# A change to a kernel

A Trainium2 kernel in raw Bass. Each change is traced through the code before it is run; then its result is given, and at the end why.

## The inputs

From the reference program:

~~~python
D_MODEL = 1024
BATCH = 1
SEQ = 512
DEPTH = 2
N_MEM = 256
BLOCK_Q = 128
MIX_WIDTH = D_MODEL
MEM_WIDTH = D_MODEL // 4
MAIN_WIDTH = MIX_WIDTH - MEM_WIDTH
MEM_HEADS = 4
MEM_DIM = MEM_WIDTH // MEM_HEADS
MLA_V = 64
MLA_HEADS = MAIN_WIDTH // MLA_V
MLA_NOPE = 64
MLA_ROPE = 32
MLA_QK = MLA_NOPE + MLA_ROPE
Q_LORA = 384
KV_LORA = 256
ROPE_THETA = 10000.0
MAX_POS_OFFSET = 4096
FOX_DIM = 64
FOX_HEADS = MAIN_WIDTH // FOX_DIM
EPS = 1e-6
N_A = (DEPTH + 1) // 2
N_B = DEPTH // 2
A_IN = Q_LORA + KV_LORA + MLA_ROPE + MEM_WIDTH + MIX_WIDTH
B_IN = 3 * MAIN_WIDTH + FOX_HEADS + MEM_WIDTH + MIX_WIDTH
DEPTH_2 = 1
CHUNK = 64
SSD_HEADS = 16
SSD_HEAD_DIM = 64
SSD_INNER = SSD_HEADS * SSD_HEAD_DIM
SSD_GROUPS = 2
SSD_STATE = 128
SSD_CONV = 4
SSD_SCAN_CHUNK = CHUNK
CONV_DIM = SSD_INNER + 2 * SSD_GROUPS * SSD_STATE
SB_HEADS = 16
SB_HEAD_DIM = 64
SB_INNER = SB_HEADS * SB_HEAD_DIM
SB_BLOCK = 128
N_BRANCH = 2
IN_COLS = sum(IN_SIZES)
_drawn_inputs = setup_inputs
def setup_inputs(seed=0):
    out = dict(first_inputs(seed))
    for name, value in second_inputs(seed + 1).items():
        if name != "x":
            out[name + "_2"] = value
    return out
def setup_inputs(seed=0):
    import zlib
    import numpy as np
    out = dict(_drawn_inputs(seed))
    spreads = {}
    factors = {'norm_post': 4.422,
     'mem_norm': 7.424,
     'q_norm_a': 6.038,
     'kv_norm_a': 3.917,
     'b_gate_2': 46.847,
     'conv_b_2': 17.932,
     'd_skip_2': 139.691,
     'norm_pre_2': 4.692,
     'dt_bias_2': 2.819,
     'a_log_2': 3.979,
     'ssd_norm_2': 23.935,
     'norm_post_2': 7.132}
    for name, (base, spread) in spreads.items():
        noise = np.random.default_rng([zlib.crc32(name.encode()), seed]).standard_normal(out[name].shape)
        drawn = base * np.exp(spread * noise) if base else spread * noise
        out[name] = __import__('jax').numpy.asarray(drawn.astype(out[name].dtype))
    for name, factor in factors.items():
        out[name] = (out[name] * factor).astype(out[name].dtype)
    return out
~~~

## The kernel

This version passes the check below. Parts that the changes do not touch are left out, as marked.

~~~python
from contextlib import ExitStack
import numpy as np
import concourse.bass as bass
from concourse import mybir
P = 128
F32 = mybir.dt.float32
I32 = mybir.dt.int32
BF16 = mybir.dt.bfloat16
F32R = mybir.dt.float32r
ALU = mybir.AluOpType
ACT = mybir.ActivationFunctionType
AX = mybir.AxisListType
ds = bass.ds
D = 1024
T = 512
MB = T // P
# ... lines 17 to 19 left out
MEM_W, MAIN_W = D // 4, D - D // 4
HD = 64
MEM_H, A_H, B_H = MEM_W // HD, MAIN_W // HD, MAIN_W // HD
# ... lines 23 to 29 left out
C_H, C_G, C_N, TAPS = 16, 2, 128, 4
# ... lines 31 to 41 left out
        self.sem, self.total = sem, 0
# ... lines 43 to 48 left out
        self.sem, self.base = sem, base
# ... lines 50 to 59 left out
        self.before = before
# ... lines 61 to 70 left out
        self.evac = evac
# ... lines 72 to 98 left out
        self.add = add
# ... lines 100 to 134 left out
class Sweep:
# ... lines 136 to 149 left out
    def item(self, n):
        p, b = self.steps[n // 2]
        X = self.pairs[p]
# ... lines 153 to 162 left out
def build(nc, i, out):
    ctx = ExitStack()
    with ctx:
        def sb(name, shape, dt=F32):
# ... lines 167 to 169 left out
        bank = [ctx.enter_context(nc.psum_tensor(f"bank{n}", [P, 512], F32)) for n in range(8)]
# ... lines 171 to 176 left out
        junk = sb("junk", [P, D])
        row = sb("row", [P, D])
        ident, tri_le, tri_gt, ones = (sb(n, [P, P]) for n in ("ident", "tri_le", "tri_gt", "ones"))
# ... lines 180 to 183 left out
        small = sb("small", [P, 64])
        eps_t = sb("eps_t", [P, 1])
        one_t = sb("one_t", [P, 1])
# ... lines 187 to 200 left out
        def cut(at, *shape):
            assert at + int(np.prod(shape)) <= ARENA, (at, shape)
            return view(arena, at, *shape)
# ... lines 204 to 223 left out
        lat = cut(L0 + 2560 + 4608, MB, LAT)
        memkT, memv = cut(ARENA - 1024, MEMB, N_MEM), cut(ARENA - 512, MEMB, MEM_W)
# ... lines 226 to 236 stand in the diff
        x_in = [cut(11264 + n * 516, 516) for n in range(2)]
        acc = [cut(11264 + 1032 + n * 512, T) for n in range(2)]
        xcT = cut(0, CONVC, T)
# ... lines 240 to 246 left out
        c_dt, c_u, dtA, acs, tot, eacs, etot, eend = (cut(23552 + n * 64, MB, C_H) for n in range(8))
        segD = [cut(24064 + n * 512, MB, P) for n in range(2)]
        att = [cut(25088 + n * 512, MB, P) for n in range(2)]
        off = cut(26112, T)
        a_neg = sb("a_neg", [P, C_H])
# ... lines 252 to 255 left out
        b_gate = cut(L0, 2 * D)
        g_tmp = [cut(L0 + 2048 + n * 512, T) for n in range(4)]
# ... lines 258 to 264 stand in the diff
        params_first = count("params_first")
        params = count("params")
# ... lines 267 to 274 left out
        C = {n: count(n) for n in (
# ... lines 276 to 284 left out
        def project(w, c0, width, n, groups, product, dst, func=ACT.Copy, loop=False, evac=True, first=0):
            rows = w.shape[0] // P
            kp = min(rows, PIECE // width)
            of_chunk = [(r, min(kp, rows - r)) for r in range(0, rows, kp)]
            of_chunk = of_chunk[first:] + of_chunk[:first]
            piece0, before = len(pieces), products[0]
            for c in range(n):
                pieces.extend((width, r) for _, r in of_chunk)
            products[0] += n * groups * len(of_chunk)
            parity = 1 - last_bank[0] if evac else 0
            banks_free = C["evac"].total - last_bank[1] if evac else C["evac"].total
            last_bank[:] = [(parity + n - 1) % 2, groups if evac else 0]
            return Projection(n=n, groups=groups, width=width, pieces=of_chunk, piece0=piece0, before=before,
                              src=None, product=product, dst=dst, func=func, loop=loop, w=w, c0=c0, parity=parity,
                              banks_free=banks_free, evac=C["evac"].take(n * groups) if evac else None)
# ... lines 300 to 309 left out
        def bank_of(S, s, g):
            return bank[4 * ((S.parity + s) % 2) + g]
        def tokens_by(k0=0):
            def product(x, w, kk, g):
# ... lines 314 to 320 stand in the diff
            return place
        def project_sp(sp, S):
            def emit(k, s):
                for j, (r0, r) in enumerate(S.pieces):
                    q = s * len(S.pieces) + j
                    p = S.piece0 + q
                    if p >= RAW or not isinstance(k, int) or k:
                        sp.wait_ge(w_rest.sem, p - RAW + 1 + S.turn * k)
                    src = S.w.rearrange("(k p) n -> p k n", p=P)[:, r0:r0 + r, ds(S.c0 + (2 * k + s) * S.width, S.width)]
                    sp.dma_start(w_raw[p % RAW][:, 0:r * S.width].rearrange("p (k n) -> p k n", k=r),
# ... lines 331 to 340 left out
        def rest(p, size):
            nc.gpsimd.tensor_tensor(w_lo[p % 2][:, 0:size], w_raw[p % RAW][:, 0:size],
                                    w_hi[p % 2][:, 0:size].bitcast(F32), ALU.subtract).then_inc(w_rest.sem, 1)
# ... lines 344 to 348 left out
        def project_pool(pool, S, early=None):
            def emit(k, s):
                for j in range(len(S.pieces)):
                    q = s * len(S.pieces) + j
                    if early and q >= S.turn - 2:
                        early(q - S.turn + 2)
                    size = piece_size(S, k, q + 2)
                    if size:
                        pool.wait_ge(w_high.sem, S.piece0 + q + 3 + S.turn * k)
                        rest(S.piece0 + q + 2, size)
            chunk_turns(pool, S, emit)
        def project_pe(pe, S, acts=None, ready=None):
            if S.banks_free > 0:
                pe.wait_ge(C["evac"].sem, S.banks_free)
            def emit(k, s):
                if S.evac and (s or not isinstance(k, int) or k):
                    pe.wait_ge(*S.evac(S.groups * (s - 1 + 2 * k)))
                for j, (r0, r) in enumerate(S.pieces):
                    q = s * len(S.pieces) + j
                    p = S.piece0 + q
                    pe.wait_ge(w_rest.sem, p + 1 + S.turn * k)
                    if ready and isinstance(k, int) and k == 0 and s == 0:
                        pe.wait_ge(*ready(sum(n for _, n in S.pieces[:j + 1])))
                    wh, wl = (w[p % 2][:, 0:r * S.width].rearrange("p (k n) -> p k n", k=r) for w in (w_hi, w_lo))
                    for g in range(S.groups):
                        if acts and isinstance(k, int) and k == 0 and q == 0:
                            pe.wait_ge(*acts.normed((g + 1) * len(acts.parts)))
                        for kk in range(r):
                            for t, (x, w) in enumerate(((acts_hi, wh), (acts_hi, wl), (acts_lo, wh))):
                                lhs, rhs = S.product(x, w[:, kk, :], r0 + kk, g)
                                mm = nc.tensor.matmul(bank_of(S, s, g)[0:lhs.shape[1], 0:rhs.shape[1]], lhs, rhs,
                                                      start=j + kk + t == 0,
                                                      stop=j == len(S.pieces) - 1 and kk == r - 1 and t == 2)
                        mm.then_inc(C["product"].sem, 1)
            chunk_turns(pe, S, emit)
        def project_act(act, S, take=None, early=None):
            def emit(k, s):
                last = len(S.pieces) - 1
                for j in range(last):
                    split_ahead_act(act, S, k, s * len(S.pieces) + j)
                for g in range(S.groups if S.evac else 0):
                    act.wait_ge(C["product"].sem, S.done(k, s, g))
                    if take:
# ... lines 392 to 398 stand in the diff
            chunk_turns(act, S, emit)
        norm_stages = []
# ... lines 401 to 426 left out
        def norm_act_step(act, N, m, ready=None, rounds=True):
            if m < N.blocks:
                if ready:
                    act.wait_ge(*ready(m))
                for a, (c0, width) in enumerate(N.norms):
# ... lines 432 to 437 left out
                    nc.scalar.activation(N.stat[:, 8 + n:9 + n], N.stat[:, n:n + 1], ACT.Sqrt,
                                         bias=eps_t[:, :], scale=1.0 / width).then_inc(N.root.sem, 1)
            if rounds and m:
                round_act(act, N, m - 1)
        def norm_pe(pe, N, ready=None):
            for m in range(N.blocks):
                if ready:
                    pe.wait_ge(*ready(m))
                for p, (a, c0, n, _, b0) in enumerate(N.parts):
# ... lines 447 to 451 left out
                    for c in range(n):
                        mm = nc.tensor.transpose(bank[b0 + m][:, c * P:(c + 1) * P],
# ... lines 454 to 489 left out
        def post_stage():
            return PostNorm(sq=C["post_sq"].take(2 * MB), sum=C["post_sum"].take(MB),
                         root=C["post_root"].take(MB), out=C["post_out"].take(3 * MB),
                         add=C["post_add"].take(2 * MB))
        AHEAD = 1
        def post_act(act, O, S, before, N=None):
            act.wait_ge(*before)
            for m in range(MB):
# ... lines 498 to 505 left out
                nc.scalar.activation(stat[:, 32 + m:33 + m], stat[:, 32 + m:33 + m], ACT.Sqrt,
                                     bias=eps_t[:, :], scale=1.0 / D).then_inc(O.root.sem, 1)
# ... lines 508 to 565 left out
        def turn_head(pe, A, k, a, which):
            pe.wait_ge(*A.staged(2 * a + which + 1 + 4 * k))
            buf, n = ((q_in, MB), (k_in, A.keys))[which]
            for b in range(n):
                mm = nc.tensor.transpose(bank[which][0:A.width, b * P:(b + 1) * P],
# ... lines 571 to 578 left out
        def attend_pe(pe, A, then=None):
            def turn(k, a, which):
                turn_head(pe, A, k, a, which)
            def score(k, j):
# ... lines 583 to 588 left out
                mm = nc.tensor.matmul(bank[2 + b][:, 0:n], qT[a][0:A.width, b * P:(b + 1) * P],
                                 kT[a][0:A.width, 0:n], start=True, stop=not A.causal)
                if A.causal:
                    mm = nc.tensor.matmul(bank[2 + b][:, n - P:n], ident_b[:, :], later_keys[:, :],
                                          start=False, stop=True)
                mm.then_inc(A.scores.sem, 1)
            def turn_probs(k, j):
# ... lines 596 to 601 left out
                for c in range(n_keys(A, b)):
                    mm = nc.tensor.transpose(bank[6][:, c * P:(c + 1) * P],
                                             probs[b][:, c * P:(c + 1) * P], ident[:, :])
                mm.then_inc(A.probT.sem, 1)
            def values(k, j):
# ... lines 607 to 613 left out
                for c in range(n):
                    mm = nc.tensor.matmul(bank[7][:, 0:HD], probsT[j % 2][:, c * P:(c + 1) * P],
# ... lines 616 to 640 left out
        def attend_act(act, A, then=None):
            def collect(k, a, which):
                collect_head(act, A, k, a, which)
            def emit(k, last):
                for j in range(8):
# ... lines 646 to 650 left out
                    nc.scalar.activation(probs[b][:, 0:n], bank[2 + b][:, 0:n], ACT.Exp,
                                         bias=stat[:, j:j + 1], accum_out=stat[:, 8 + j:9 + j]
# ... lines 653 to 699 left out
        def sweep_pe(pe, A, turn_in, counts):
            steps = len(A.steps)
            def score(s):
# ... lines 703 to 713 left out
                for e in range(2):
                    mm = nc.tensor.matmul(bank[2 + (2 * s + e) % 4][:, 0:n], X.q(e)[:, b * P:(b + 1) * P],
                                          X.k(e)[:, 0:n], start=True, stop=not X.causal)
                for e in range(2) if X.causal else ():
                    mm = nc.tensor.matmul(bank[2 + (2 * s + e) % 4][:, n - P:n], ident_b[:, :], later_keys[:, :],
                                          start=False, stop=True)
                mm.then_inc(A.scored.sem, 1)
            def turn_w(i):
# ... lines 722 to 726 left out
                for c in range(A.item(i)[4]):
                    mm = nc.tensor.transpose(bank[6 + i % 2][:, c * P:(c + 1) * P],
                                             w2[i % 4][:, c * P:(c + 1) * P], ident[:, :])
                mm.then_inc(A.turned.sem, 1)
            def values(p):
                if not 0 <= p < len(A.pairs):
                    return
                X = A.pairs[p]
# ... lines 735 to 737 left out
                for c in range(X.keys):
                    q0 = c * P if X.causal else 0
                    for e in range(2):
                        mm = nc.tensor.matmul(bank[1][e * HD:(e + 1) * HD, q0:T], X.v(c, e), wT2[e][:, c, q0:T],
# ... lines 742 to 826 left out
        def gated_low(dve, A, c):
# ... lines 828 to 830 left out
            nc.vector.tensor_tensor(acts_lo[:, at, :], gateT[:, at, :], acts_hi[:, at, :].bitcast(F32),
                                    ALU.subtract).then_inc(A.low.sem, 1)
# ... lines 833 to 852 left out
        tb = tokens_by()
# ... lines 854 to 870 left out
        def mem_attend(layer):
            return attend_stage(MEM_H, HD, MEMB, False, HD ** -0.5, head_of(q_mem, HD),
                                head_of(memkv[:, layer], HD), rows_of(memkv[:, layer], HD, MEM_W),
                                none, none, MAIN_W)
# ... lines 875 to 877 left out
        pA_out = project(i["w_out"][0], 0, 512, 2, MB, tb, None, evac=False)
        post = [post_stage()]
# ... lines 880 to 890 stand in the diff
        def half(t, e):
            return t[HD * e:HD * e + HD, :]
        def mem_pair(p):
            return Pair(MEMB, False, lambda e: half(q_memT[:, p], e), lambda e: half(memkT[:, p], e),
                        lambda c, e: memv[:, c, (2 * p + e) * HD:(2 * p + e + 1) * HD], B_H // 2 + p)
        def fox_pair(p):
            return Pair(MB, True, lambda e: half(qT2[p % 2], e), lambda e: half(kT2[p % 2], e),
                        lambda c, e: b_v[:, c, (2 * p + e) * HD:(2 * p + e + 1) * HD], p,
                        lambda e: f_rows[:, 2 * p + e, :], (qk_in.sem, 2 * p + 2), (f_in[p].sem, 32))
        MP = MEM_H // 2
        attB = sweep_stage([mem_pair(p) for p in range(MP)] + [fox_pair(p) for p in range(B_H // 2)])
        def fox_sp(sp):
            S = pB_qk
            for q in range(S.n):
                p = S.piece0 + q
                sp.wait_ge(w_rest.sem, p - RAW + 1)
                c0 = q % 2 * MAIN_W + q // 2 * P
                sp.dma_start(w_raw[p % RAW][:, :].rearrange("p (k n) -> p k n", k=KD),
                             S.w.rearrange("(k p) n -> p k n", p=P)[:, :, c0:c0 + P]).then_inc(w_in[p % RAW].sem, 16)
                if q == 0:
# ... lines 911 to 917 stand in the diff
            def turn_in(n):
                for _ in range(n):
                    q, x = done[0] // 24, done[0] % 24
                    p, kk, t = S.piece0 + q, x // 3, x % 3
# ... lines 922 to 927 left out
                    mm = nc.tensor.matmul(bank[0][:, :], w[:, kk * P:(kk + 1) * P], acts[:, kk, :],
                                          start=x == 0, stop=x == 23)
                    if x == 23:
                        mm.then_inc(C["product"].sem, 1)
# ... lines 932 to 968 left out
        def fox_dve(dve):
            def after(s):
                if s == 4 * (MP + B_H // 2 - 1):
                    dve.wait_ge(C["product"].sem, pB_qk.done_after(0, pB_qk.n - 1, 0))
                if s >= 4 * (MP + B_H // 2 - 1) + 2:
                    gated_low(dve, attB, s - 4 * (MP + B_H // 2 - 1) - 2)
# ... lines 975 to 977 left out
        pB_out = project(i["w_out"][1], 0, 512, 2, MB, tb, None, evac=False, first=3)
        post.append(post_stage())
        pre.append(norm_stage(h, MB, whole, whole_parts, G_PRE[2], pB_out, (gain_in.sem, 32)))
# ... lines 981 to 988 stand in the diff
        pre_qkv = norm_stage(h, MB, whole, whole_parts, G_QKV, pC_ssd, (gain_in.sem, 64))
        pC_v = project(wc, Q0 + 2 * D, 512, 2, MB, tb, to_columns(s_v))
        pC_zs = project(wc, ZS0, 256, 4, 2, by_tokens, to_rows(gateT), ACT.Silu)
        pC_qk = project(wc, Q0, P, 2 * C_H // 2, 1, by_tokens, None, evac=False)
        pC_sb = project(i["w_sb_proj_2"][0], 0, 512, 2, MB, tb, to_columns(y_sb))
        pre_gate = norm_stage(h, MB, whole, whole_parts, G_GATE, pC_sb, (gain_in.sem, 80))
        pC_gate = project(wc, G0, 512, 4, MB, tb, None)
        ytM = norm_stage(y_ssd, MB, [], no_norm, None, pC_gate)
        pC_out = project(i["w_out_2"][0], 0, 512, 2, MB, tb, None, evac=False)
        post.append(post_stage())
# ... lines 999 to 1005 stand in the diff
            "g_sig", "g_merge", "g_done")}
        started = {}
        sem = {n: c.sem for n, c in misc.items()}
        def chain(eng, name):
            def link(ins):
                misc[name].total += 1
                ins.then_inc(sem[name], 1)
                eng.wait_ge(sem[name], misc[name].total)
            return link
# ... lines 1015 to 1017 left out
        def ssd_act(act):
            S = pC_x
            def silu(k, n):
                act.wait_ge(sem["conv_acc"], n + 1 + 4 * k)
                nc.scalar.activation(xcT[:, ds(4 * k + n, 1), :].rearrange("p o t -> p (o t)"),
                                     acc[n % 2], ACT.Silu).then_inc(sem["conv_out"], 1)
            def take(k, s, g):
                n = s * S.groups + g
                if reached(k, n, 2):
                    act.wait_ge(sem["conv_acc"], n - 1 + 4 * k)
                nc.scalar.activation(x_in[n % 2][:, TAPS - 1:TAPS - 1 + T], bank_of(S, s, g)[:, :],
                                     ACT.Copy).then_inc(S.evac.sem, 1)
# ... lines 1030 to 1048 stand in the diff
            for g in range(C_G):
                def emit_heads(k, last, g=g):
                    for a in range(2):
                        n = GH * g + a
# ... lines 1053 to 1055 left out
                        nc.scalar.activation(att[a].rearrange("p m l -> p (m l)"), bank[4 + a][:, :],
                                             ACT.Exp).then_inc(sem["ssd_exp"], 1)
                turns(act, GH // 2, emit_heads)
            act.wait_ge(sem["ssd_y"], C_H)
            project_act(act, pC_z)
            norm_act(act, ssd_norm, lambda m: (sem["ssd_gated"], m + 1))
            norm_act(act, pre_qkv, rounds=False)
# ... lines 1063 to 1070 stand in the diff
                    pe.wait_ge(sem["xT_out"], f - 3)
                for c in range(4):
                    src = xcT[:, 4 * (f % 2) + c, f // 2 * P:(f // 2 + 1) * P] if f < 2 * MB else \
# ... lines 1074 to 1080 stand in the diff
                                          xcT[:, XC + C_G + g, m * P:(m + 1) * P], start=True, stop=True)
                mm.then_inc(sem["ssd_sc"], 1)
            pe.wait_ge(sem["ssd_dt"], 2)
            for n, w in enumerate((tri_le, ones, tri_gt)):
                mm = nc.tensor.matmul(bank[2][:, n * 64:(n + 1) * 64], w[:, :],
                                      dtA.rearrange("p m h -> p (m h)"), start=True, stop=True)
            mm.then_inc(sem["sums"], 1)
            pe.wait_ge(sem["xT_out"], XT)
            for g in range(C_G):
# ... lines 1090 to 1096 left out
                def diag(k, a, g=g):
# ... lines 1098 to 1102 left out
                    for m in range(MB):
                        mm = nc.tensor.matmul(bank[6 + b][:, m * HD:(m + 1) * HD], att[b][:, m, :],
                                              c_xdt[:, m, ds((n + 2 * k) * HD, HD)], start=True, stop=True)
                    mm.then_inc(sem["ssd_diag"], 1)
# ... lines 1107 to 1115 left out
            pe.wait_ge(sem["ssd_sc_out"], C_G)
            pe.wait_ge(sem["ssd_ready"], 5)
# ... lines 1118 to 1133 left out
            pe.wait_ge(*pC_z.evac(2 * MB))
            norm_pe(pe, ssd_norm)
            project_pe(pe, pC_ssd, ssd_norm)
            pe.wait_ge(*pC_ssd.evac(2 * MB))
            norm_pe(pe, pre_qkv)
        def ssd_pool(pool, link):
            pool.wait_ge(sem["xT_out"], 2 * MB)
# ... lines 1141 to 1145 left out
            pool.wait_ge(sem["ssd_dt"], 2)
            for g in range(C_G):
                def emit(k, last, g=g):
                    for a in range(2):
# ... lines 1150 to 1152 left out
                        nc.gpsimd.tensor_tensor(
                            segD[a], tri_le[:, :].unsqueeze(1).to_broadcast([P, MB, P]),
                            dtA[:, :, ds(n + 2 * k, 1)].to_broadcast([P, MB, P]),
                            ALU.mult).then_inc(sem["ssd_seg_in"], 1)
# ... lines 1157 to 1162 stand in the diff
                for g in range(S.groups):
                    n = s * S.groups + g
                    src, to, taps = x_in[n % 2], acc[n % 2], conv_taps(4 * k + n)
                    dve.wait_ge(*S.evac(n + 1 + 4 * k))
                    if reached(k, n, 2):
                        dve.wait_ge(sem["conv_out"], n - 1 + 4 * k)
                    nc.vector.tensor_scalar(to, src[:, 0:T], taps[0], conv_b[:, ds(4 * k + n, 1)],
                                            ALU.mult, ALU.add).then_inc(sem["conv_in"], 1)
                    for t in range(1, TAPS):
                        dve.wait_ge(sem["conv_in"], 3 * n + t + 12 * k)
# ... lines 1173 to 1185 stand in the diff
                                        bank[g][:, :].rearrange("p (m l) -> p m l", m=MB),
                                        tri_le[:, :].unsqueeze(1).to_broadcast([P, MB, P]),
                                        ALU.mult).then_inc(sem["ssd_sc_out"], 1)
            dve.wait_ge(sem["xT_out"], 2 * MB)
            by_head = "p m (h d) -> p (m h) d"
            link(nc.vector.tensor_tensor(c_xdt.rearrange(by_head, d=HD), c_x.rearrange(by_head, d=HD),
                                         c_dt.rearrange("p m h -> p (m h)").unsqueeze(2).to_broadcast([P, MB * C_H, HD]),
                                         ALU.mult))
            dve.wait_ge(sem["ssd_ready"], 4)
            nb = MB - 1
            nc.vector.tensor_tensor(c_xd[:, 0:nb].rearrange(by_head, d=HD), c_xdt[:, 0:nb].rearrange(by_head, d=HD),
                                    eend[:, 0:nb].rearrange("p m h -> p (m h)").unsqueeze(2).to_broadcast([P, nb * C_H, HD]),
                                    ALU.mult).then_inc(sem["ssd_ready"], 1)
            dve.wait_ge(sem["pool_self"], started["y"])
            for g in range(C_G):
                def weigh(k, a, g=g):
                    n = GH * g + a
                    dve.wait_ge(sem["ssd_exp"], n + 1 + 2 * k)
                    nc.vector.tensor_tensor(att[a], att[a], c_sc[:, g],
                                            ALU.mult).then_inc(sem["ssd_att"], 1)
                def add(k, a, g=g):
# ... lines 1207 to 1209 left out
                    nc.vector.tensor_tensor(y, y, bank[6 + a % 2][:, 0:MB * HD].rearrange("p (m d) -> p m d", m=MB),
                                            ALU.add).then_inc(sem["ssd_y"], 1)
# ... lines 1212 to 1274 left out
        def stick_pe(pe):
            S = pC_qk
            done = [0]
            def turn_in(n):
                for _ in range(n):
# ... lines 1280 to 1282 left out
                    p, kk, t = S.piece0 + q, x // 3, x % 3
# ... lines 1284 to 1289 left out
                    mm = nc.tensor.matmul(bank[0][:, :], w[:, kk * P:(kk + 1) * P], acts[:, kk, :],
# ... lines 1291 to 1294 left out
            def score(s):
# ... lines 1296 to 1306 left out
                for e in range(2):
                    mm = nc.tensor.matmul(bank[2 + (2 * s + e) % 4][:, n - P:n], ident_b[:, :], not_before[:, :],
                                          start=False, stop=True)
                mm.then_inc(sem["z"], 1)
            def turn_w(i):
# ... lines 1312 to 1317 left out
                for c in range(b + 1):
                    mm = nc.tensor.transpose(bank[6 + i % 2][:, c * P:(c + 1) * P],
                                             w_[i % 4][:, c * P:(c + 1) * P], ident[:, :])
                mm.then_inc(sem["turned_w"], 1)
            def values(p):
# ... lines 1323 to 1327 left out
                for c in range(MB):
                    for e in range(2):
                        mm = nc.tensor.matmul(bank[1][e * HD:(e + 1) * HD, c * P:T],
# ... lines 1331 to 1401 left out
        def stick_dve(dve):
# ... lines 1403 to 1428 left out
            for c in range(PAIRS):
                dve.wait_ge(sem["y_hi"], c + 1)
                dve.wait_ge(sem["s_y"], c + 1)
                nc.vector.tensor_tensor(acts_lo[:, c, :], gateT[:, c, :], acts_hi[:, c, :].bitcast(F32),
                                        ALU.subtract).then_inc(sem["y_lo"], 1)
# ... lines 1434 to 1445 left out
        def gates_dve(dve):
            S = pC_gate
            dve.wait_ge(row_in.sem, 64)
            def merge(n):
# ... lines 1450 to 1453 left out
                if c < 2:
                    nc.vector.tensor_tensor(y, y, t, ALU.mult).then_inc(sem["g_done"], 1)
                else:
                    nc.vector.tensor_tensor(t, y_sb[:, m, c % 2 * 512:c % 2 * 512 + 512], t,
                                            ALU.mult).then_inc(sem["g_merge"], 1)
                    dve.wait_ge(sem["g_merge"], n - 2 * MB + 1)
                    nc.vector.tensor_tensor(y, y, t, ALU.add).then_inc(sem["g_done"], 1)
            dve.wait_ge(*pC_sb.evac(2 * MB))
            for n in range(4 * MB):
# ... lines 1463 to 1466 left out
                nc.vector.tensor_tensor(g_tmp[m], bank_of(S, c, m)[:, :], b_gate[:, c * 512:(c + 1) * 512],
                                        ALU.add).then_inc(S.evac.sem, 1)
# ... lines 1469 to 1474 left out
        def _(sp):
            for m in range(MB):
                sp.dma_start(h[:, m, :], i["x"][0, m * P:(m + 1) * P, :]).then_inc(loaded_x[m].sem, 16)
            project_sp(sp, pA_lat)
            sp.dma_start(mem_in, i["mem"][0].rearrange("(m p) d -> p m d", p=P)).then_inc(loaded_mem.sem, 16)
# ... lines 1480 to 1486 stand in the diff
                project_sp(sp, S)
            for m in range(MB):
                sp.wait_ge(*post[2].add(2 * m + 2))
                sp.dma_start(out[0, m * P:(m + 1) * P, :], h[:, m, :]).then_inc(stored.sem, 16)
            sp.wait_ge(stored.sem, 16 * MB)
        @block.gpsimd
        def _(pool):
            link = chain(pool, "pool_self")
            for t, v in ((ident, 0.0), (tri_le, 1.0), (tri_gt, 1.0), (ident_b, 0.0),
# ... lines 1496 to 1533 left out
            project_pool(pool, pA_out)
            post_pool(pool, post[0])
            pool.dma_start(row[:, :], i["norm_post"][1:2, :].partition_broadcast(P)).then_inc(row_in.sem, 16)
            for S in (pB_v, pB_f, pB_qm, pB_gate, pB_qk):
                project_pool(pool, S)
            pool.wait_ge(*attB.lowest(8 * (MP + 1)))
# ... lines 1540 to 1547 stand in the diff
            pool.wait_ge(sem["ssd_y"], C_H)
            pool.wait_ge(sem["ssd_ready"], 5)
            pool.dma_start(G_QKV, i["norm_pre_2"].partition_broadcast(P)).then_inc(gain_in.sem, 16)
            for S in (pC_z, pC_ssd, pC_v, pC_zs, pC_qk):
                project_pool(pool, S)
            pool.wait_ge(sem["s_out"], C_H // 2)
# ... lines 1554 to 1560 left out
        def _(act):
# ... lines 1562 to 1568 left out
            with nc.allow_non_contiguous_dma("a few parameters, once"):
                act.dma_start(pos_i[:, :], i["positions"].rearrange("o (m p) -> p (o m)", p=P)).then_inc(params.sem, 16)
                act.dma_start(G_MEM, i["mem_norm"].partition_broadcast(P)).then_inc(gain_first.sem, 16)
                act.dma_start(G_LAT[:, 0:Q_LORA], i["q_norm_a"].partition_broadcast(P)).then_inc(gain_first.sem, 16)
                act.dma_start(G_LAT[:, Q_LORA:], i["kv_norm_a"].partition_broadcast(P)).then_inc(gain_first.sem, 16)
# ... lines 1574 to 1580 stand in the diff
            act.wait_ge(sem["rope_ang"], 1)
            nc.scalar.activation(trig, turned, ACT.Sin).then_inc(sem["rope_trig"], 1)
            project_act(act, pA_qm)
            norm_act(act, pre_mem, lambda m: (loaded_mem.sem, 16), rounds=False)
            project_act(act, pA_gate)
            norm_act(act, latent, rounds=False)
            round_all_act(act, pre_mem)
            for S in p_mem:
                project_act(act, S)
            round_all_act(act, latent)
            project_act(act, pA_q)
            project_act(act, pA_kv, early=lambda: enter_act(act, attA))
# ... lines 1593 to 1595 left out
            nc.scalar.preload_act_table_set("sqrt_and_others")
            project_act(act, pA_out)
            post_act(act, post[0], pA_out, latent.sq(2 * MB), pre[1])
# ... lines 1599 to 1607 stand in the diff
            nc.scalar.preload_act_table_set("sqrt_and_others")
            project_act(act, pB_out)
            post_act(act, post[1], pB_out, pre[1].sq(MB), pre[2])
            ssd_act(act)
            project_act(act, pC_v)
            project_act(act, pC_zs)
            stick_act(act)
            norm_act(act, pre_gate, rounds=False)
            project_act(act, pC_sb)
# ... lines 1617 to 1623 left out
        def _(dve):
            link = chain(dve, "dve_self")
            dve.wait_ge(consts.sem, 1)
            norm_dve(dve, pre[0])
            dve.wait_ge(params.sem, 16 * 5)
# ... lines 1629 to 1650 left out
            dve.wait_ge(sem["conv_turned"], 1)
            link(nc.vector.tensor_copy(conv_kb[:, :, :].rearrange("p t c -> p (t c)"), bank[7][:, 0:(TAPS + 1) * CONVC]))
            def rotate(x1, x2, y1, y2, c, s, t):
                for n, (x, f) in enumerate(((x1, c), (x2, s), (x2, c), (x1, s))):
                    ins = nc.vector.tensor_tensor(t[n], x, f, ALU.mult)
# ... lines 1656 to 1665 left out
            for m in range(MB):
                v = a_q[:, m, :].rearrange("p (h c) -> p h c", c=QK_A)
                x1, x2 = v[:, :, NOPE:NOPE + HALF], v[:, :, NOPE + HALF:QK_A]
                b = [trig[:, n, m, :].unsqueeze(1).to_broadcast([P, A_H, HALF]) for n in (1, 0)]
                ins = rotate(x1, x2, x1, x2, b[0], b[1], [t[:, m * A_H:(m + 1) * A_H, :] for t in rot])
            ins.then_inc(sem["rope_done"], 1)
            attend_dve(dve, attA)
# ... lines 1673 to 1685 stand in the diff
            stick_dve(dve)
            norm_dve(dve, pre_gate)
# ... lines 1688 to 1691 left out
        def _(pe):
# ... lines 1693 to 1700 left out
            nc.tensor.transpose(bank[7][:, 0:rows], conv_rows[:, :], ident[0:rows, 0:rows]).then_inc(sem["conv_turned"], 1)
# ... lines 1702 to 1708 left out
            project_pe(pe, pA_kv)
# ... lines 1710 to 1715 left out
            project_pe(pe, pA_out, ytA)
            norm_pe(pe, pre[1])
# ... lines 1718 to 1731 stand in the diff
            pe.wait_ge(*attB.gated(len(attB.pairs)))
            project_pe(pe, pB_out, ready=attB.low)
# ... lines 1734 to 1736 left out
            project_pe(pe, pC_v, pre_qkv)
            project_pe(pe, pC_zs)
            pe.wait_ge(*pC_zs.evac(2 * MB))
            stick_pe(pe)
            pe.wait_ge(sem["s_y"], C_H // 2)
            project_pe(pe, pC_sb, ready=lambda n: (sem["y_lo"], n))
# ... lines 1743 to 1760 left out
~~~

## The check

Each version is built for the chip and then run in the instruction-level simulator with its race detector on. The run must end, and the outputs must be finite and agree with the reference within bounds. A version can fail by a data race, a semaphore race, a deadlock, NaN or inf, wrong values, a read of memory that it has not written, or a refusal by the build. The simulator fills memory that was never written with NaN and refuses most reads of bytes that still belong to an earlier tile. The race detector takes semaphore waits and drains, with what follows from them, as order. Queue order serves between TensorE's matmuls and transposes, except in the row-tile case below; on another engine it does not order a compute instruction's write after an earlier compute instruction's read, whatever the distance. It also counts as data races, when nothing orders them, two engines on one PSUM bank and 32-partition quadrant, reads included; two matmuls from different row tiles of one tiling mode into one bank and quadrant; and two Pool instructions in which different Q7 cores both read or both write the same 16 partitions, the cores being counted from each operand's start partition. A wait on an engine's compute instruction covers its earlier compute instructions. Most reads of SBUF or PSUM bytes last written under another tensor's name are refused, padding included.

## Change 1, to the kernel above

~~~diff
--- before.py
+++ after.py
@@ -226,11 +226,12 @@
         q_memT = cut(ARENA - 3072, 2, T)
         gateT = cut(W0, KD, T)
         b_v = cut(L0, MB, MAIN_W)
-        b_f, b_t, b_u = (cut(6144 + n * 48, MB, B_H) for n in range(3))
         P0 = L0 + MB * MAIN_W
         qT2 = [cut(P0 + n * 512, T) for n in range(2)]
         kT2 = [cut(P0 + 1024 + n * 512, T) for n in range(2)]
         far = [cut(P0 + 2048 + n * 512, T) for n in range(2)]
+        f_pre, f_log = far[0][0:B_H], far[1][0:B_H]
+        f_sum = junk[0:B_H, 0:T]
         f_rows = cut(17920, B_H, T)
         w2 = [cut(4096 + n * 512, T) for n in range(4)]
         wT2 = [cut(n * 2048, MB, T) for n in range(2)]
@@ -258,7 +259,7 @@
         G_PRE = [cut(at, D) for at in (0, 14336, 17920)]
         G_MEM, G_LAT, G_SSD = cut(1024, D), cut(2048, Q_LORA + KV_LORA), cut(24064, D)
         G_QKV, G_GATE = cut(11264, D), cut(L0 + 4096, D)
-        bf_row, dtb_row = small[:, 0:B_H], small[:, 12:28]
+        bf_col, dtb_row = small[0:B_H, 60:61], small[:, 12:28]
         alog_row, dskip_row = small[:, 28:44], small[:, 44:60]
         loaded_x = [count(f"loaded_x{m}") for m in range(MB)]
         loaded_mem = count("loaded_mem")
@@ -314,7 +315,7 @@
                 return x[:, k0 + kk, g * P:(g + 1) * P], w
             return product
         def by_tokens(x, w, kk, g):
-            return w[:, g * P:(g + 1) * P], x[:, kk, :]
+            return w[:, g * P:min((g + 1) * P, w.shape[1])], x[:, kk, :]
         def to_columns(dst, c0=0):
             def place(S, k, s, g):
                 return dst[:, g, ds((2 * k + s) * S.width + c0, S.width)]
@@ -392,7 +393,8 @@
                         take(k, s, g)
                     else:
                         to = S.dst(S, k, s, g)
-                        nc.scalar.activation(to, bank_of(S, s, g)[:, 0:to.shape[1]], S.func).then_inc(S.evac.sem, 1)
+                        nc.scalar.activation(to, bank_of(S, s, g)[0:to.shape[0], 0:to.shape[1]],
+                                             S.func).then_inc(S.evac.sem, 1)
                 if early and s == S.n - 1:
                     early()
                 split_ahead_act(act, S, k, s * len(S.pieces) + last)
@@ -880,11 +882,10 @@
         pre.append(norm_stage(h, MB, whole, whole_parts, G_PRE[1], pA_out, (gain_in.sem, 16)))
         wb = i["w_in_b"][0]
         pB_v = project(wb, 2 * MAIN_W, 384, 2, MB, tb, to_columns(b_v))
-        pB_f = project(wb, 3 * MAIN_W, B_H, 1, MB, tb, to_columns(b_f))
+        pB_f = project(wb, 3 * MAIN_W, B_H, 1, 1, by_tokens, lambda S, k, s, g: f_pre)
         pB_qm = project(wb, 3 * MAIN_W + B_H, MEM_W, 1, 2, by_tokens, to_rows(q_memT))
         pB_gate = project(wb, 3 * MAIN_W + B_H + MEM_W, 256, 4, 2, by_tokens, to_rows(gateT), ACT.Silu)
         pB_qk = project(wb, 0, P, B_H, 1, by_tokens, None, evac=False)
-        sum_bank = bank_of(pB_gate, 0, MB - 1)
         qk_in = count("qk_in")
         f_out = count("f_out")
         f_in = [count(f"f_in{n}") for n in range(B_H // 2)]
@@ -911,7 +912,7 @@
                     sp.wait_ge(f_out.sem, 1)
                 for a in range(2) if q % 2 else ():
                     a += q - 1
-                    sp.dma_start(f_rows[:, a, :], junk[a:a + 1, 0:T].unsqueeze(1).to_broadcast([1, P, T])).then_inc(f_in[q // 2].sem, 16)
+                    sp.dma_start(f_rows[:, a, :], f_sum[a:a + 1, :].unsqueeze(1).to_broadcast([1, P, T])).then_inc(f_in[q // 2].sem, 16)
         def fox_pe(pe):
             S = pB_qk
             done = [0]
@@ -981,8 +982,10 @@
         wc = i["w_in_2"][0]
         Z0, X0, DT0, Q0 = 0, INNER, INNER + CONV, INNER + CONV + C_H
         ZS0, G0 = Q0 + 3 * D, Q0 + 4 * D
+        dtT = junk[0:C_H, 0:T]
+        pC_dt = project(wc, DT0, C_H, 1, 1, by_tokens, lambda S, k, s, g: dtT)
+        dt_bank = bank_of(pC_dt, 0, 3)
         pC_x = project(wc, X0, 256, 6, 2, by_tokens, None, loop=True)
-        pC_dt = project(wc, DT0, C_H, 1, MB, tb, to_columns(c_dt))
         pC_z = project(wc, Z0, 512, 2, MB, tb, to_columns(c_x), ACT.Silu)
         ssd_norm = norm_stage(c_y, MB, [(0, 512), (512, 512)], [(0, 0, 4, 0, 0), (1, 512, 4, 4, 4)], G_SSD, pC_z, (gain_in.sem, 64))
         pC_ssd = project(i["w_ssd_proj_2"][0], 0, 512, 2, MB, tb, to_columns(y_ssd))
@@ -999,7 +1002,7 @@
         misc = {n: count(n) for n in (
             "pool_self", "dve_self", "act_self", "rope_ang", "rope_trig", "rope_done", "kr_done",
             "gates_in", "gates_exp", "gates_log", "sums", "sums_out",
-            "conv_turned", "conv_in", "conv_acc", "conv_out", "xT_turned", "xT_out", "ssd_dt", "ssd_sc", "ssd_sc_out",
+            "conv_turned", "dt_turned", "conv_in", "conv_acc", "conv_out", "xT_turned", "xT_out", "ssd_dt", "ssd_sc", "ssd_sc_out",
             "ssd_seg", "ssd_seg_in", "ssd_exp", "ssd_att", "ssd_diag", "ssd_y", "ssd_state",
             "ssd_prev", "ssd_off", "ssd_off_out", "ssd_ready", "ssd_gated",
             "z", "qk", "sig", "scan", "scan_one", "w", "turned_w", "wT", "s_out", "s_y", "y_hi", "y_lo",
@@ -1030,19 +1033,19 @@
                 if reached(k, n, 1):
                     silu(k, n - 1)
             act.wait_ge(*pre[2].normed(1))
+            project_act(act, pC_dt)
+            act.wait_ge(sem["ssd_dt"], 1)
+            nc.scalar.activation(acs, acs, ACT.Exp).then_inc(sem["ssd_ready"], 1)
+            act.wait_ge(sem["ssd_ready"], 1)
+            nc.scalar.activation(acs, acs, ACT.Ln, bias=one_t[:, :]).then_inc(sem["ssd_ready"], 1)
+            nc.scalar.activation(a_neg[:, :], alog_row, ACT.Exp).then_inc(sem["ssd_ready"], 1)
             project_act(act, S, take)
             silu(S.n // 2 - 1, 3)
-            project_act(act, pC_dt)
             for f in range(XT):
                 act.wait_ge(sem["xT_turned"], f + 1)
                 to = c_x[:, f // 2, f % 2 * 512:f % 2 * 512 + 512] if f < 2 * MB else \
                     c_B[:, f - 2 * MB].rearrange("p m n -> p (m n)")
                 nc.scalar.activation(to, bank[4 + f % 4][:, :], ACT.Copy).then_inc(sem["xT_out"], 1)
-            act.wait_ge(sem["ssd_dt"], 1)
-            nc.scalar.activation(acs, acs, ACT.Exp).then_inc(sem["ssd_ready"], 1)
-            act.wait_ge(sem["ssd_ready"], 1)
-            nc.scalar.activation(acs, acs, ACT.Ln, bias=one_t[:, :]).then_inc(sem["ssd_ready"], 1)
-            nc.scalar.activation(a_neg[:, :], alog_row, ACT.Exp).then_inc(sem["ssd_ready"], 1)
             act.wait_ge(sem["sums"], 2)
             nc.scalar.activation(cut(23552 + 5 * 64, 3 * MB * C_H), bank[2][:, 0:3 * MB * C_H],
                                  ACT.Exp).then_inc(sem["ssd_ready"], 1)
@@ -1063,8 +1066,13 @@
             project_act(act, pC_ssd)
             round_all_act(act, pre_qkv)
         def ssd_pe(pe):
+            project_pe(pe, pC_dt)
+            pe.wait_ge(*pC_dt.evac(1))
+            for m in range(MB):
+                mm = nc.tensor.transpose(dt_bank[:, m * C_H:(m + 1) * C_H], dtT[:, m * P:(m + 1) * P],
+                                         ident[0:C_H, 0:C_H])
+            mm.then_inc(sem["dt_turned"], 1)
             project_pe(pe, pC_x)
-            project_pe(pe, pC_dt)
             pe.wait_ge(sem["conv_out"], CONVC)
             for f in range(XT):
                 if f >= 4:
@@ -1074,7 +1082,6 @@
                         xcT[:, XC + f - 2 * MB, c * P:(c + 1) * P]
                     mm = nc.tensor.transpose(bank[4 + f % 4][:, c * P:(c + 1) * P], src, ident[:, :])
                 mm.then_inc(sem["xT_turned"], 1)
-            pe.wait_ge(*pC_dt.evac(MB))
             for g in range(C_G):
                 for m in range(MB):
                     mm = nc.tensor.matmul(bank[g][:, m * P:(m + 1) * P], xcT[:, XC + g, m * P:(m + 1) * P],
@@ -1157,6 +1164,14 @@
                 turns(pool, GH // 2, emit)
         def ssd_dve(dve, link):
             S = pC_x
+            dve.wait_ge(sem["dt_turned"], 1)
+            link(nc.vector.tensor_tensor(c_u, dt_bank[:, 0:MB * C_H].rearrange("p (m h) -> p m h", m=MB),
+                                         dtb_row.unsqueeze(1).to_broadcast([P, MB, C_H]), ALU.add))
+            nc.vector.scalar_tensor_tensor(acs, c_u, -1.0, c_u, ALU.mult, ALU.min).then_inc(sem["ssd_dt"], 1)
+            dve.wait_ge(sem["ssd_ready"], 3)
+            link(nc.vector.scalar_tensor_tensor(c_dt, c_u, 0.0, acs, ALU.max, ALU.add))
+            nc.vector.scalar_tensor_tensor(dtA, c_dt, -1.0, a_neg[:, :].unsqueeze(1).to_broadcast([P, MB, C_H]),
+                                           ALU.mult, ALU.mult).then_inc(sem["ssd_dt"], 1)
             for b in range(2):
                 link(nc.vector.memset(x_in[b][:, 0:TAPS - 1], 0.0))
             def emit(k, s):
@@ -1173,13 +1188,6 @@
                         ins = nc.vector.scalar_tensor_tensor(to, src[:, t:t + T], taps[t], to, ALU.mult, ALU.add)
                         ins.then_inc(sem["conv_in" if t < TAPS - 1 else "conv_acc"], 1)
             chunk_turns(dve, S, emit)
-            dve.wait_ge(*pC_dt.evac(MB))
-            link(nc.vector.tensor_tensor(c_u, c_dt, dtb_row.unsqueeze(1).to_broadcast([P, MB, C_H]), ALU.add))
-            nc.vector.scalar_tensor_tensor(acs, c_u, -1.0, c_u, ALU.mult, ALU.min).then_inc(sem["ssd_dt"], 1)
-            dve.wait_ge(sem["ssd_ready"], 3)
-            link(nc.vector.scalar_tensor_tensor(c_dt, c_u, 0.0, acs, ALU.max, ALU.add))
-            nc.vector.scalar_tensor_tensor(dtA, c_dt, -1.0, a_neg[:, :].unsqueeze(1).to_broadcast([P, MB, C_H]),
-                                           ALU.mult, ALU.mult).then_inc(sem["ssd_dt"], 1)
             for g in range(C_G):
                 dve.wait_ge(sem["ssd_sc"], g + 1)
                 nc.vector.tensor_tensor(c_sc[:, g],
@@ -1480,7 +1488,7 @@
             for S in (pA_qm, pA_gate, *p_mem, pA_q, pA_kv, pA_out, pB_v, pB_f, pB_qm, pB_gate):
                 project_sp(sp, S)
             fox_sp(sp)
-            for S in (pB_out, pC_x, pC_dt, pC_z, pC_ssd, pC_v, pC_zs):
+            for S in (pB_out, pC_dt, pC_x, pC_z, pC_ssd, pC_v, pC_zs):
                 project_sp(sp, S)
             stick_sp(sp)
             for S in (pC_sb, pC_gate, pC_out):
@@ -1540,8 +1548,8 @@
             pool.dma_start(G_PRE[2], i["norm_pre_2"].partition_broadcast(P)).then_inc(gain_in.sem, 16)
             project_pool(pool, pB_out)
             post_pool(pool, post[1])
+            project_pool(pool, pC_dt)
             project_pool(pool, pC_x)
-            project_pool(pool, pC_dt)
             ssd_pool(pool, link)
             pool.wait_ge(sem["ssd_seg"], C_H)
             pool.dma_start(G_SSD, i["ssd_norm_2"].partition_broadcast(P)).then_inc(gain_in.sem, 16)
@@ -1574,7 +1582,8 @@
                 act.dma_start(conv_rows[0:TAPS * CONVC, :], i["conv_w_2"][0].rearrange("t (c p) -> (t c) p", p=P)).then_inc(loaded_conv.sem, 16)
                 act.dma_start(conv_rows[TAPS * CONVC:(TAPS + 1) * CONVC, :],
                               i["conv_b_2"][0].rearrange("(c p) -> c p", p=P)).then_inc(loaded_conv.sem, 16)
-                for n, r in (("b_f", bf_row), ("dt_bias_2", dtb_row), ("a_log_2", alog_row), ("d_skip_2", dskip_row)):
+                act.dma_start(bf_col, i["b_f"].rearrange("o h -> h o")).then_inc(params.sem, 16)
+                for n, r in (("dt_bias_2", dtb_row), ("a_log_2", alog_row), ("d_skip_2", dskip_row)):
                     act.dma_start(r, i[n].partition_broadcast(P)).then_inc(params.sem, 16)
             project_act(act, pA_lat)
             act.wait_ge(params.sem, 16 * 5)
@@ -1599,9 +1608,9 @@
             project_act(act, pB_v)
             project_act(act, pB_f)
             act.wait_ge(sem["gates_in"], 1)
-            nc.scalar.activation(b_t, b_t, ACT.Exp).then_inc(sem["gates_exp"], 1)
+            nc.scalar.activation(f_log, f_log, ACT.Exp).then_inc(sem["gates_exp"], 1)
             act.wait_ge(sem["gates_exp"], 1)
-            nc.scalar.activation(b_t, b_t, ACT.Ln, bias=one_t[:, :]).then_inc(sem["gates_log"], 1)
+            nc.scalar.activation(f_log, f_log, ACT.Ln, bias=one_t[0:B_H, :]).then_inc(sem["gates_log"], 1)
             project_act(act, pB_qm, lambda k, s, g: scaled_rows(pB_qm, s, g))
             project_act(act, pB_gate)
             fox_act(act)
@@ -1673,13 +1682,13 @@
             attend_dve(dve, attAm)
             norm_dve(dve, ytA)
             post_dve(dve, post[0], (row_in.sem, 16), pre[1])
-            dve.wait_ge(*pB_f.evac(MB))
-            link(nc.vector.tensor_tensor(b_f, b_f, bf_row.unsqueeze(1).to_broadcast([P, MB, B_H]), ALU.add))
-            nc.vector.scalar_tensor_tensor(b_t, b_f, -1.0, b_f, ALU.mult, ALU.min).then_inc(sem["gates_in"], 1)
+            dve.wait_ge(*pB_f.evac(1))
+            link(nc.vector.tensor_scalar(f_pre, f_pre, bf_col, None, ALU.add))
+            nc.vector.scalar_tensor_tensor(f_log, f_pre, -1.0, f_pre, ALU.mult, ALU.min).then_inc(sem["gates_in"], 1)
+            link(nc.vector.tensor_scalar(f_pre, f_pre, -1.0, 0.0, ALU.mult, ALU.max))
             dve.wait_ge(sem["gates_log"], 1)
-            nc.vector.scalar_tensor_tensor(b_u, b_f, 0.0, b_t, ALU.min, ALU.subtract).then_inc(sem["gates_in"], 1)
-            dve.wait_ge(sem["sums"], 1)
-            nc.vector.tensor_scalar(junk[0:B_H, 0:T], sum_bank[0:B_H, :], -1.0, None, ALU.mult).then_inc(f_out.sem, 1)
+            link(nc.vector.tensor_tensor(f_log, f_pre, f_log, ALU.add))
+            nc.vector.tensor_tensor_scan(f_sum, f_log, f_log, 0.0, ALU.add, ALU.bypass).then_inc(f_out.sem, 1)
             fox_dve(dve)
             post_dve(dve, post[1], (row_in.sem, 32), pre[2])
             ssd_dve(dve, link)
@@ -1718,14 +1727,6 @@
             project_pe(pe, pB_v, pre[1])
             project_pe(pe, pB_f)
             project_pe(pe, pB_qm)
-            pe.wait_ge(*pB_f.evac(MB))
-            pe.wait_ge(sem["gates_in"], 2)
-            for m in range(MB):
-                for c in range(m + 1):
-                    mm = nc.tensor.matmul(sum_bank[0:B_H, m * P:(m + 1) * P], b_u[:, c, :],
-                                          (tri_le if c == m else ones)[:, :], start=c == 0, stop=c == m)
-            mm.then_inc(sem["sums"], 1)
-            pe.wait_ge(f_out.sem, 1)
             project_pe(pe, pB_gate)
             pe.wait_ge(*pB_gate.evac(2 * MB))
             fox_pe(pe)
~~~

### Trace

1. Hunks in order.
- Names: `b_f, b_t, b_u` go. `f_pre`, `f_log` are partitions 0-11 of `far[0]`, `far[1]`; `f_sum` is `junk[0:12, 0:512]`.
- `bf_row` becomes `bf_col = small[0:12, 60:61]`.
- `by_tokens` clips the weight slice at the weight's width; `project_act` clips the bank's partitions.
- `pB_f` becomes 1 chunk, 1 group, `by_tokens`; `sum_bank` goes.
- `fox_sp` broadcasts rows of `f_sum`.
- `pC_dt` moves ahead of `pC_x`, writes `dtT = junk[0:16, 0:512]`, and `dt_bank = bank_of(pC_dt, 0, 3)`.
- New semaphore `dt_turned`.
- `ssd_act`, `ssd_pe`, `ssd_dve`: the dt work moves ahead of the convolution.
- SP and Pool orders swap `pC_dt` and `pC_x`.
- The `b_f` DMA becomes a column load.
- ACT, DVE: gates run on `[12, 512]`; the sum becomes a `tensor_tensor_scan`.
- PE: the block of prefix-sum matmuls with `.then_inc(sem["sums"], 1)` goes, and so do its waits.

2. Shapes of `pB_f`. With width 12, `w[:, 0:min(128, 12)]` is a [128, 12] stationary operand and `x[:, kk, :]` is 512 columns. The output is `bank_of(...)[0:12, 0:512]`, one full 2 KiB bank, so it is legal. ACT reads `[0:12, 0:512]` into `f_pre`, [12, 512]. Evac count: n * groups = 1, and DVE waits `pB_f.evac(1)`. For older users such as `pB_qm` with width 256, min(128, 256) and min(256, 256) leave the slices as they were. These close.

3. Is `bf_col` written before its first read? The DMA is `act.dma_start(bf_col, i["b_f"].rearrange("o h -> h o"))` inside the non-contiguous allowance. The increments on `params` are positions 1, b_f 1 and three rows, five in all, and DVE waits `params.sem, 16 * 5`. Column 60 lies past `dskip_row`, which ends at 60, and inside the 64 columns of `small`.

4. Do the gates give the right number? `f_pre` = x + b. `f_log` = min(-f, f) = -|f|, then Exp, then Ln with bias 1: log(1 + e^-|f|). `f_pre` becomes max(-f, 0). The sum is softplus(-f), positive. The old value was -(cumulative sum of min(f, 0) - log(...)), the same quantity. The scan with ADD and BYPASS carries state + data0 from 0.0, so it is the cumulative sum along tokens, which are now the free axis. Both inputs start at partition 0, one quadrant. Values agree.

5. Order among these gate instructions. DVE raises `gates_in` after -|f|; ACT waits for 1, runs Exp, waits `gates_exp` 1, and runs Ln with `one_t[0:B_H, :]`. DVE's rewrite of `f_pre` goes through `link`, so it has a wait behind it. Does it follow the earlier read of `f_pre` by `scalar_tensor_tensor`? On DVE, queue order does not serve as order for a compute instruction's write after a compute instruction's read under the check, and between `.then_inc(sem["gates_in"], 1)` and `link(nc.vector.tensor_scalar(f_pre, f_pre, -1.0, 0.0, ...))` DVE waits for nothing. The earlier instruction reads `f_pre` and the next writes it. That is a write after a read on one engine with no semaphore: a candidate race. The passing code can be compared for what the check tolerates: `nc.scalar.activation(a_neg ...)` does not touch the same bytes, and the conv chain waits on `conv_in` between its steps. No printed line orders this pair.

6. What closes or leaves open that pair? The DVE instruction before it, `link(nc.vector.tensor_scalar(f_pre, f_pre, bf_col, ...))`, has a wait, but that does not cover the later `scalar_tensor_tensor`. The next wait on DVE is the one inside the second `link`, issued after the write. The Trainium skill, in the VectorE page, says a DRAIN follows each DVE op and the next op starts once the pipe is empty, or earlier if it is not held, yet warns that this is not a data-visibility fence; that warning concerns read-after-write. The check states that on an engine other than TensorE queue order "does not order a compute instruction's write after an earlier compute instruction's read, whatever the distance". So the pair is unordered on every schedule.

7. Checking the operands once more. First: `scalar_tensor_tensor(f_log, f_pre, -1.0, f_pre, ALU.mult, ALU.min)`, reading partitions 0-11 of `far[0]`, columns 0-511. Second: `tensor_scalar(f_pre, f_pre, -1.0, 0.0, ALU.mult, ALU.max)`, writing exactly those bytes. They overlap in full. The old code had `b_f` only read after its bias add, so no such pair stood there. The pair is unordered by the check's wording.

8. The removed `sums` increment. Before, PE raised `sums` in the fox block (1) and in `ssd_pe` (2). ACT still has `act.wait_ge(sem["sums"], 2)`. Now the only printed increment is `mm.then_inc(sem["sums"], 1)` after the three matmuls with `tri_le, ones, tri_gt`, which runs once. The value ends at 1, ACT waits for ever, so `ssd_ready` never reaches 4, and DVE's `dve.wait_ge(sem["ssd_ready"], 4)` stalls too. Could an unseen line supply another? With one, the old `sums` 1 and 2 waits would have been met ahead of their own producers, so the printed pair is what fits. This is a certain deadlock, in the third block.

9. The rest, briefly. `pB_out` leaves `last_bank` parity 1, so `pC_dt` has parity 0: product in bank 0, `dt_bank` = bank 3. `pC_x` then takes parity 1, banks 4 and 5, and in its second chunk banks 0 and 1; DVE's read of bank 3 meets neither. `dtT` is written by ACT and PE waits `pC_dt.evac(1)`; the transposes write [128, 16] four times into columns 0-63. `ssd_ready` counts 1, 2, 3 stay in order. SP, PE, ACT and Pool all take `pC_dt` before `pC_x`, matching the creation order of the pieces. Writers of `far` in the sweep stand in lines left out.

10. Weighing. Two faults stand. The missing `sums` increment stops the run for certain: the wait for 2 was left unchanged while its first producer was deleted. The write-after-read pair on `f_pre` comes earlier in the program, but its standing depends on how the detector treats adjacent in-place work on DVE: the old `rotate` also works in place on `x1, x2`, with its lines partly left out. The deadlock rests on plain counting and needs no such reading. The forecast is that the run hangs with ACT at `sums` 2; a data race on `f_pre` is the second possibility.

Verdict before the run: it deadlocks (chance of passing: 2 in 100).

### Result

The version deadlocked.

~~~text
DeadlockException: Deadlock detected!
simulate(): machine quiescent with 25 timeline(s) still parked — deadlock:
  The program has branches, so an instruction said to be still to come may never run.
  Core 0: ACT is stuck at I-2453 (Activation, kernel.py:1050): sums (Sem171) is 1 and must be >= 2. Everything found on this core that adds to it has run; PE I-9686 (Matmult, kernel.py:1092) is the last in program order.
  Core 0: DVE is stuck at I-4960 (TensorTensor, kernel.py:1204): ssd_ready (Sem193) is 3 and must be >= 4. ACT I-2453 (Activation, kernel.py:10
~~~

## Trying a fix

Step 8 found this: ACT's `act.wait_ge(sem["sums"], 2)` sees only the PE increment at line 1092, and DVE's `ssd_ready` wait for 4 hangs behind it. The threshold must become 1. Steps 5 to 7's unordered `f_pre` rewrite needs a wait on `gates_in`. The message is cut.

~~~diff
--- before.py
+++ after.py
@@ -1047,5 +1047,5 @@
                     c_B[:, f - 2 * MB].rearrange("p m n -> p (m n)")
                 nc.scalar.activation(to, bank[4 + f % 4][:, :], ACT.Copy).then_inc(sem["xT_out"], 1)
-            act.wait_ge(sem["sums"], 2)
+            act.wait_ge(sem["sums"], 1)
             nc.scalar.activation(cut(23552 + 5 * 64, 3 * MB * C_H), bank[2][:, 0:3 * MB * C_H],
                                  ACT.Exp).then_inc(sem["ssd_ready"], 1)
@@ -1686,4 +1686,5 @@
             link(nc.vector.tensor_scalar(f_pre, f_pre, bf_col, None, ALU.add))
             nc.vector.scalar_tensor_tensor(f_log, f_pre, -1.0, f_pre, ALU.mult, ALU.min).then_inc(sem["gates_in"], 1)
+            dve.wait_ge(sem["gates_in"], 1)
             link(nc.vector.tensor_scalar(f_pre, f_pre, -1.0, 0.0, ALU.mult, ALU.max))
             dve.wait_ge(sem["gates_log"], 1)
~~~

The three `sums` matmuls raise the semaphore once, so ACT passes and its Exp brings `ssd_ready` to 4, then DVE to 5. The new DVE wait is met by the instruction just before it and cannot hang. No count moves. The risk is a fault that the deadlock hid, in the reuse of `junk` or `far` through lines left out; the bank and piece counts agree, so a pass is likely. Chance of passing: 82 in 100.

The patched version passed the check.

The run confirms the `sums` threshold of 1, which cures the deadlock with the wait still covering ACT's read of `bank[2]`; the patched version was not run on a chip. The `gates_in` wait was not tested alone. By the check's stated rule the `f_pre` pair is unordered without such a wait or an explicit drain, since queue order on DVE does not order a compute instruction's write after an earlier compute instruction's read; no printed message reports a race there, although DVE had executed both instructions before it stuck at line 1204.

## Why change 1 failed

The deciding rule is plain counting in the code: a wait for at least a count cannot pass when all the increments of the semaphore sum to less. Before the change, the prefix-sum block supplied the first of the two increments, so ACT's threshold of 2 was met only after both blocks had run. The increment left is attached to the last of the three matmuls. A chip would hang too (not run), since the Trainium skill's page on debugging hangs lists unsatisfiable semaphore waits as a cause.

The trace in hindsight. The forecast was right, and by the true cause: step 8 decides it. Its doubt about an unseen increment is settled by the message, which found none left to run.

Steps 5 to 7 rest the `f_pre` race on the check's wording, and by that wording the pair is unordered. The only fault reported was the deadlock, so of "Two faults stand" in step 10 a run confirmed one; the `f_pre` pair was executed and not reported. The patched version passed with a wait added there, so its pass cannot show whether the pair would have been reported, and it settles nothing about the chip. The bank and parity numbers in step 9 recount correctly.

To carry over. When a change removes a block that increments a semaphore used again later, recount every remaining absolute wait on that semaphore against the increments that are left, on all engines.
